# A change to a kernel

A Trainium2 kernel in Tile. Each change is traced through the code before it is run; then its result is given, and at the end why.

## The inputs

From the reference program:

~~~python
D_MODEL = 1024
BATCH = 1
SEQ = 512
DEPTH = 2
GRID_W = 64
CTX_LEN = 256
D_MIX = D_MODEL
D_FF = 2816
N_MOD = 9
EPS = 1e-6
GLA_H = 4
GLA_DK = 32
GLA_DV = 64
GLA_LORA = 16
GLA_TAU = 16.0
GLA_CHUNK = 64
SSM_H = 4
SSM_P = 64
SSM_G = 2
SSM_N = 64
SSM_CONV = 3
SSM_CHUNK = 64
SSM_DI = SSM_H * SSM_P
SSM_CONV_CH = SSM_DI + 2 * SSM_G * SSM_N
RWKV_H = 4
RWKV_N = 64
RWKV_D = RWKV_H * RWKV_N
RWKV_W_LORA = 64
RWKV_A_LORA = 64
RWKV_G_LORA = 128
RWKV_GN_EPS = 64e-5
ATT_HQ = 4
ATT_HKV = 2
ATT_GROUP = ATT_HQ // ATT_HKV
ATT_HD = 64
ATT_BLOCK = 128
ROPE_THETA = 10000.0
ROPE_AXIS_DIM = ATT_HD // 2
GLA_COLS = [GLA_H * GLA_DK, GLA_H * GLA_DK, GLA_H * GLA_DV, GLA_H * GLA_DV, GLA_LORA]
SSM_COLS = [SSM_DI, SSM_CONV_CH, SSM_H]
RWKV_COLS = [RWKV_D, RWKV_D, RWKV_D, RWKV_W_LORA, RWKV_A_LORA, RWKV_G_LORA]
ATT_COLS = [ATT_HQ * ATT_HD, ATT_HKV * ATT_HD, ATT_HKV * ATT_HD]
GROUP_COLS = [sum(GLA_COLS), sum(SSM_COLS), sum(RWKV_COLS), sum(ATT_COLS)]
~~~

The reference program's inputs, by name, type and shape:

~~~text
x: float32 [1, 512, 1024]
c: float32 [1, 1024]
ctx: float32 [1, 256, 1024]
c_ctx: float32 [1024]
norm_g: float32 [2, 3, 1024]
w_mod: float32 [2, 1024, 9216]
b_mod: float32 [2, 9216]
ffn_in: float32 [2, 2, 1024, 5632]
ffn_out: float32 [2, 2, 2816, 1024]
w_in: float32 [2, 1024, 3092]
w_out: float32 [2, 1024, 1024]
gla_w_dec: float32 [2, 2, 16, 128]
gla_b_dec: float32 [2, 2, 128]
gla_norm: float32 [2, 64]
ssm_conv_w: float32 [2, 3, 512]
ssm_conv_b: float32 [2, 512]
ssm_dt_bias: float32 [2, 2, 4]
ssm_a_log: float32 [2, 2, 4]
ssm_d: float32 [2, 4]
ssm_norm: float32 [2, 256]
rwkv_shift_mu: float32 [2, 2, 1024]
rwkv_w0: float32 [2, 2, 256]
rwkv_w_dec: float32 [2, 2, 64, 256]
rwkv_a0: float32 [2, 256]
rwkv_w_a: float32 [2, 64, 256]
rwkv_w_g: float32 [2, 128, 256]
rwkv_k_k: float32 [2, 256]
rwkv_k_a: float32 [2, 256]
rwkv_r_k: float32 [2, 4, 64]
rwkv_ln_g: float32 [2, 256]
rwkv_ln_b: float32 [2, 256]
att_q_norm: float32 [2, 64]
att_k_norm: float32 [2, 64]
~~~

## The kernel

This version passes the check below. Parts that the changes do not touch are left out, as marked.

~~~python
import math
from contextlib import ExitStack
import concourse.bass as bass
import concourse.tile as tile
from concourse import mybir
F32 = mybir.dt.float32
F32R = mybir.dt.float32r
BF16 = mybir.dt.bfloat16
I32 = mybir.dt.int32
AF = mybir.ActivationFunctionType
ALU = mybir.AluOpType
AX = mybir.AxisListType
PSUM = bass.MemoryType.PSUM
DRAM = bass.MemoryType.DRAM
L = 2
D = 1024
KD = 8
NX = 512
NC = 256
NT = 768
# ... lines 21 to 26 left out
for _n, _w in (("ng", 24), ("bm", 72), ("gb", 2), ("gn", 1), ("cw", 12), ("cb", 4), ("sd", 2), ("sn", 2),
               ("mu", 16), ("w0", 4), ("a0", 2), ("kk", 2), ("ka", 2), ("rk", 2), ("lg", 2), ("lb", 2),
# ... lines 29 to 31 left out
NV = _o
# ... lines 33 to 42 left out
class Net:
    def __init__(self, ctx, tc, A, out):
        self.ctx, self.tc, self.nc, self.A, self.out = ctx, tc, tc.nc, A, out
    def load(self, dst, src, eng=None):
        (eng or self.nc.sync).dma_start(out=dst, in_=src)
    def mm(self, out, lhsT, rhs, start=True, stop=True, skip=False):
        self.nc.tensor.matmul(out, lhsT=lhsT, rhs=rhs, start=start, stop=stop, skip_group_check=skip)
    def mm3(self, out, whi, wlo, hhi, hlo, first, last, n):
        segs = [(0, NX)] + ([(NX, NT)] if n == NT else [])
        prods = [(whi, hhi), (whi, hlo), (wlo, hhi)]
        for i, (w, h) in enumerate(prods):
            for a, b in segs:
                self.mm(out[:, a:b], w, h[:, a:b], start=first and i == 0, stop=last and i == 2)
    def split(self, hi, lo, src):
        self.nc.scalar.activation(out=hi, in_=src, func=AF.Copy)
        self.nc.vector.tensor_tensor(lo, src, hi.bitcast(F32), op=ALU.subtract)
# ... lines 59 to 61 left out
    def v(self, l, name, i=0, w=1):
        o = VEC[name] + i
        return self.vec[l][:, o:o + w]
    def rsqrt(self, pool, val, n, cap=None, tag=""):
# ... lines 66 to 69 left out
        nc.vector.tensor_scalar(t.bitcast(I32), val.bitcast(I32), 1, None, op0=ALU.logical_shift_right)
        nc.vector.tensor_scalar(r.bitcast(I32), t.bitcast(I32), -1, 0x5F3759DF, op0=ALU.mult, op1=ALU.add)
        nc.vector.tensor_scalar(hv, val, -0.5, None, op0=ALU.mult)
        for _ in range(3):
            nc.vector.tensor_tensor(t, r, hv, op=ALU.mult)
            nc.vector.tensor_tensor(t, t, r, op=ALU.mult)
            nc.vector.scalar_tensor_tensor(out=r, in0=t, scalar=1.5, in1=r, op0=ALU.add, op1=ALU.mult)
        if cap is not None:
            nc.vector.tensor_scalar(r, r, cap, None, op0=ALU.min)
        return r
    def consts(self):
        ctx, tc, nc, A = self.ctx, self.tc, self.nc, self.A
        cp = ctx.enter_context(tc.tile_pool(name="cp", bufs=1))
        self.cst = cp.tile([128, NCST], F32, name="cst")
        self.vec = [cp.tile([128, NV], F32, name=f"vec{l}") for l in range(L)]
        self.mod = [cp.tile([128, 2, 72], F32, name=f"mod{l}") for l in range(L)]
        self.gs = [cp.tile([128, 2, 24], F32, name=f"gs{l}") for l in range(L)]
        self.hg = [cp.tile([128, 2, 24], F32, name=f"hg{l}") for l in range(L)]
        self.hp = ctx.enter_context(tc.tile_pool(name="hp", bufs=1))
        self.dp = ctx.enter_context(tc.tile_pool(name="dp", bufs=1, space=DRAM))
        self.xd = self.dp.tile([KD, 128, NT], F32, name="xd")
        self.ident = self.c("id", 128)
    def new_h(self):
        hi = [self.hp.tile([128, NT], F32R, tag=f"hh{k}", name=f"hh{k}") for k in range(KD)]
        lo = [self.hp.tile([128, NT], F32R, tag=f"hl{k}", name=f"hl{k}") for k in range(KD)]
        return hi, lo
    def open_dense(self):
        st = ExitStack()
        tc = self.tc
        p = lambda **k: st.enter_context(tc.tile_pool(reuse_waits="tile", **k))
# ... lines 100 to 112 stand in the diff
        hi = pool.tile([128, nk, w], F32R, tag="whi", name="whi")
        lo = pool.tile([128, nk, w], F32R, tag="wlo", name="wlo")
# ... lines 115 to 121 stand in the diff
        nc.scalar.activation(out=self.cb, in_=self.cb, func=AF.Silu)
    def mod_tile(self, l, j):
        nc = self.nc
        w = self.mp.tile([128, D], F32, tag="wm", name="wm")
        self.load(w, self.A["w_mod"][l, j])
        for s in range(2):
# ... lines 128 to 235 stand in the diff
            for j in range(8 * i, 8 * i + 8):
                calls.append(lambda j=j: self.mod_tile(l, j))
            calls.append(lambda i=i: self.mod_done(l, i))
        return calls
    def spill_x(self, nt):
        for k in range(KD):
            self.load(self.xd[k, :, :nt], self.X[k][:, :nt])
    def reload_x(self, nt):
        for k in range(KD):
            self.load(self.X[k][:, :nt], self.xd[k, :, :nt])
    def open_mix(self):
        st = ExitStack()
        self.rp = st.enter_context(self.tc.tile_pool(name="rp", bufs=1, reuse_waits="tile"))
        self.turn = 0
        return st
    def open_first(self):
        st = ExitStack()
        p = lambda **k: st.enter_context(self.tc.tile_pool(reuse_waits="tile", **k))
        self.gx = p(name="gs", bufs=1)
        self.gw = p(name="gw", bufs=2)
        self.wq = p(name="wq", bufs=3)
        self.sp = p(name="s1", bufs=1)
        self.pj = p(name="pk", bufs=2, space=PSUM)
        self.pm = p(name="pn", bufs=2, space=PSUM)
        self.rbank = "pg"
        return st
    def open_second(self):
# ... lines 263 to 265 left out
        self.sp = p(name="s2", bufs=1)
        self.pm = p(name="pr", bufs=4, space=PSUM)
        self.pj = p(name="pa", bufs=1, space=PSUM)
# ... lines 269 to 276 left out
    def y_tile(self, y, k):
        y[k] = self.hp.tile([128, NT], F32, tag=f"hl{k}", name=f"y{k}")
        return y[k]
    BANKS = {"pg": 2, "ps": 2, "pr": 3, "pc": 2, "po": 1}
    def bank(self, tag=None):
        tag = tag or self.rbank
        return self.pm.tile([128, 512], F32, tag=tag, name=tag, bufs=self.BANKS[tag])
    def proj(self, l, name, h, n=NT):
        ti = TILES.index(name)
        hi, lo = h
        pt = self.pj.tile([128, 1024], F32, tag="pj", name="pj")
        for q in range(2):
            sl = slice(4 * q, 4 * q + 4)
            whi, wlo = self.weights(self.A["w_in"][l, ti, :, sl], 4, 128, self.wq)
            for kk in range(4):
                k = 4 * q + kk
                self.mm3(pt, whi[:, kk], wlo[:, kk], hi[k], lo[k], k == 0, k == KD - 1, n)
        return pt
    def copy(self, dst, src, eng=0):
        if eng:
            self.nc.vector.tensor_copy(dst, src)
        else:
            self.nc.scalar.activation(out=dst, in_=src, func=AF.Copy)
    def scan(self, out, src, d):
        if d:
            out, src = out[:, ::-1], src[:, ::-1]
        self.nc.vector.tensor_tensor_scan(out, self.c("rst", NT), src, 0.0, ALU.mult, ALU.add)
    def group_stats(self, sqs, sel, n, nt, tag):
        ps = self.bank(tag)
        m = n * len(sqs)
        for t in range(nt // 128):
            for i, sq in enumerate(sqs):
                self.mm(ps[:, t * m + i * n:t * m + i * n + n], sq[:, 128 * t:128 * t + 128], sel)
        return ps[:, :nt // 128 * m]
    def spread(self, r, m, i, n, nt, w, tag):
        nc = self.nc
        nb = nt // 128
        w = w.rearrange("p (t a b) -> p t a b", a=n, b=128 // n)[:, :nb]
        rv = r.rearrange("p (t m) -> p t m", m=m)[:, :, i * n:i * n + n]
        nc.scalar.activation(out=w, in_=rv.unsqueeze(3).to_broadcast([128, nb, n, 128 // n]), func=AF.Copy)
        step = 3 if nb == 6 else nb
        for t0 in range(0, nb, step):
# ... lines 319 to 322 left out
            yield slice(128 * t0, 128 * (t0 + step)), ps[:, :128 * step]
    def segs(self, nt):
        return ((0, NX), (NX, NT))[:1 if nt == NX else 2]
    def tokmajor(self, dst, src, tag, eng=0):
        for t0 in (0, 3):
            ps = self.bank(tag)
            for t in range(3):
                self.nc.tensor.transpose(ps[:, 128 * t:128 * t + 128], src[:, 128 * (t0 + t):128 * (t0 + t) + 128],
# ... lines 331 to 334 left out
    def x_gla_in(self, l, h, nt, U):
        for name, n in (("misc", NT), ("gk", NT), ("gq", nt)):
            pt = self.proj(l, name, h, n)
            t = dict(gq=U[0], gk=U[1], misc=U[2])[name]
            rows = slice(0, 32) if name == "misc" else slice(0, 128)
            self.copy(t[rows, :n], pt[rows, :n])
        self.vT = []
        for i in range(2):
            pt = self.proj(l, f"gv{i}", h)
            t = self.gw.tile([128, NT], F32, tag="w", name="gv", bufs=3)
            self.copy(t, pt[:, :NT])
            self.vT.append(self.gt(f"vT{i}", (6, 128)))
            self.tokmajor(self.vT[i], t, "pg", i)
    def x_gla_dir(self, l, d, U, nt):
# ... lines 349 to 351 left out
        bias = self.v(l, "gb", d)
        e, ls = w("e"), w("ls")
        for a, b in self.segs(NT):
            zp = self.bank("pg")
            self.mm(zp[:, :b - a], self.sw[0:16, 768 + 128 * d:896 + 128 * d], misc[0:16, a:b])
            nc.scalar.activation(out=e[:, a:b], in_=zp[:, :b - a], func=AF.Abs, bias=bias)
            nc.vector.tensor_scalar(ls[:, a:b], zp[:, :b - a], bias, 0.0, op0=ALU.add, op1=ALU.min)
        nc.scalar.activation(out=e, in_=e, func=AF.Exp, scale=-1.0)
        nc.scalar.activation(out=e, in_=e, func=AF.Ln, bias=self.c("one", 1))
# ... lines 361 to 363 left out
        nc.scalar.activation(out=P, in_=ls, func=AF.Exp, scale=1.0 / 16)
        nc.scalar.activation(out=ls, in_=ls, func=AF.Exp, scale=-1.0 / 16)
# ... lines 366 to 372 left out
        nc.gpsimd.tensor_tensor(kd.rearrange("p (c t) -> p c t", t=64), kn.rearrange("p (c t) -> p c t", t=64),
                                dec.unsqueeze(2).to_broadcast([128, 12, 64]), op=ALU.mult)
# ... lines 375 to 378 left out
        for t in range(6):
            for e in range(2):
                es = slice(64 * e, 64 * e + 64)
                for hh in range(4):
                    self.mm(pss[e][32 * hh:32 * hh + 32, 64 * t:64 * t + 64], kt[es, t, 32 * hh:32 * hh + 32],
# ... lines 384 to 386 left out
        for n, nx in zip(order, order[1:]):
# ... lines 388 to 393 left out
    def x_gla_block(self, l, b, D, yg):
        nc, gw = self.nc, self.gw
        mask = self.c("mgb", 256).rearrange("p (d t) -> p d t", d=2).unsqueeze(1).to_broadcast([128, 2, 2, 128])
        am = []
        for hh in range(4):
            hs = slice(32 * hh, 32 * hh + 32)
            pa = self.bank("pg")
            for tt in range(2):
                t = 2 * b + tt
                ts = slice(128 * t, 128 * t + 128)
                for d in range(2):
                    self.mm(pa[:, 256 * tt + 128 * d:256 * tt + 128 * d + 128], D[d][1][hs, ts], D[d][0][hs, ts])
# ... lines 406 to 409 left out
            am.append(a2)
        for hp in range(2):
            py = self.bank("pg")
            for tt in range(2):
                for e in range(2):
                    hh = 2 * hp + e
                    self.mm(py[64 * e:64 * e + 64, 128 * tt:128 * tt + 128],
                            self.vT[hp][:, 2 * b + tt, 64 * e:64 * e + 64], am[hh][:, tt])
            for c in range(4):
                n = 4 * b + c
                for e in range(2):
                    hs = slice(64 * hp + 32 * e, 64 * hp + 32 * e + 32)
                    for d in range(2):
                        self.mm(py[64 * e:64 * e + 64, 256 + 64 * c:320 + 64 * c], D[d][2][hs, n],
                                D[d][0][hs, 64 * n:64 * n + 64], d == 0, d == 1, skip=True)
# ... lines 425 to 427 left out
    def gate(self, l, name, h, nt, tag):
        nc = self.nc
        pt = self.proj(l, name, h, nt)
        g = self.gt(tag)
        nc.scalar.activation(out=g[:, :nt], in_=pt[:, :nt], func=AF.Tanh, scale=0.5)
        nc.vector.scalar_tensor_tensor(out=g[:, :nt], in0=g[:, :nt], scalar=1.0, in1=pt[:, :nt],
                                       op0=ALU.add, op1=ALU.mult)
        return g
    def x_gla_end(self, l, yg, g, y, nt):
        nc = self.nc
        nb = nt // 128
        sqs = []
        for i in range(2):
            sq = self.gt(f"cb{i}")
            nc.scalar.activation(out=sq[:, :nt], in_=yg[i][:, :nt], func=AF.Square)
            sqs.append(sq)
        st = self.group_stats(sqs, self.c("hs", 2), 2, nt, "pg")
        val = self.sp.tile([128, 24], F32, tag="val24_g", name="val")
        nc.vector.tensor_scalar(val[:, :4 * nb], st, 1.0 / 64, EPS, op0=ALU.mult, op1=ALU.add)
        rs = self.rsqrt(self.sp, val[:, :4 * nb], 4 * nb, tag="g")
        gh = self.gt("gh", (1,))
        nc.vector.tensor_scalar(gh, self.v(l, "gn"), 0.5, None, op0=ALU.mult)
        for i in range(2):
            w = self.gw.tile([128, NT], F32, tag="w", name="spr", bufs=3)
            for sl, ps in self.spread(rs, 4, i, 2, nt, w, "pg"):
                nc.vector.scalar_tensor_tensor(out=yg[i][:, sl], in0=yg[i][:, sl], scalar=gh, in1=ps,
                                               op0=ALU.mult, op1=ALU.mult)
            nc.gpsimd.tensor_tensor(self.y_tile(y, i)[:, :nt], g[i][:, :nt], yg[i][:, :nt], op=ALU.mult)
    def x_ssm_in(self, l, h, nt):
        nc = self.nc
        F = []
        for i, name in enumerate(("xs0", "xs1", "sB", "sC")):
            n = nt if name == "sC" else NT
            u = self.proj(l, name, h, n)
            cv = self.gw.tile([128, NT], F32, tag="ws", name="cv")
            nc.scalar.activation(out=cv[:, :n], in_=u[:, :n], func=AF.Identity, scale=self.v(l, "cw", 4 + i),
                                 bias=self.v(l, "cb", i))
            for a, b in self.segs(n):
# ... lines 466 to 470 left out
            nc.scalar.activation(out=f[:, :n], in_=cv[:, :n], func=AF.Tanh, scale=0.5)
            nc.vector.scalar_tensor_tensor(out=f[:, :n], in0=f[:, :n], scalar=1.0, in1=cv[:, :n],
                                           op0=ALU.add, op1=ALU.mult)
            F.append(f)
        return F
    def x_ssm(self, l, F, misc, need_ctx):
        nc, gw = self.nc, self.gw
        nt = NT if need_ctx else NX
# ... lines 479 to 486 left out
        for t in range(6):
            self.mm(pd[:, 32 * t:32 * t + 32], misc[0:32, 128 * t:128 * t + 128], self.ident[0:32, 0:32])
# ... lines 489 to 493 left out
        for d in range(2):
            nc.vector.tensor_tensor(dt[:, d], pdv, db[:, d].unsqueeze(1).to_broadcast([128, 6, 4]), op=ALU.add)
        nc.scalar.activation(out=u, in_=dt, func=AF.Abs)
        nc.scalar.activation(out=u, in_=u, func=AF.Exp, scale=-1.0)
# ... lines 498 to 510 left out
        nc.vector.tensor_tensor(u, dt, ea.unsqueeze(2).to_broadcast([128, 2, 6, 4]), op=ALU.mult)
# ... lines 512 to 525 left out
        for b in blocks:
            for g in range(2):
                gs = slice(64 * g, 64 * g + 64)
# ... lines 529 to 538 left out
        for g in range(2):
            W = self.gt("sW", (6, 2, 64))
            for d in range(2):
                last = 0 if d else 63
                sg = self.gt("sg", (6, 2, 64))
# ... lines 544 to 582 left out
        for d in range(2):
# ... lines 584 to 617 left out
            for b in blocks:
                bs = slice(256 * b, 256 * b + 256)
                for g in range(2):
                    gs = slice(64 * g, 64 * g + 64)
# ... lines 622 to 627 left out
    def x_ssm_end(self, l, F, z, y, nt):
        nc = self.nc
        nb = nt // 128
# ... lines 631 to 637 left out
                th = self.gw.tile([128, NT], F32, tag="ws", name="th")
# ... lines 639 to 641 left out
        val = self.sp.tile([128, 6], F32, tag="val6_s", name="val")
        nc.vector.tensor_scalar(val[:, :nb], st, 1.0 / 256, EPS, op0=ALU.mult, op1=ALU.add)
        rs = self.rsqrt(self.sp, val[:, :nb], nb, tag="s")
        w = self.gw.tile([128, NT], F32, tag="ws", name="spr")
        for g in range(2):
            self.y_tile(y, 2 + g)
        for sl, ps in self.spread(rs, 1, 0, 1, nt, w, "ps"):
# ... lines 649 to 654 left out
        ps = self.proj(l, name, h, n)
# ... lines 656 to 663 left out
    def sigmoid_from(self, out, src, bias=None):
# ... lines 665 to 667 left out
    def x_rwkv_consts(self, l):
# ... lines 669 to 673 left out
        self.half = self.rp.tile([128, 6], F32, tag="half", name="half")
        nc.vector.tensor_scalar(self.half, self.v(l, "w0", 0, 6), 0.5, None, op0=ALU.mult)
        self.sw = self.rp.tile([128, 1024], F32, tag="sw", name="sw")
# ... lines 677 to 684 left out
    def x_rwkv_prep(self, l, hp, r, k, v):
        nc = self.nc
        a = self.room(f"qd{hp}")
        for sl, ps in self.lora(slice(64, 128), slice(128 * hp, 128 * hp + 128), self.wa):
            nc.scalar.activation(out=a[:, sl], in_=ps, func=AF.Tanh, scale=0.5, bias=self.half[:, 4 + hp:5 + hp])
        nc.vector.tensor_scalar(a, a, 0.5, 0.5, op0=ALU.mult, op1=ALU.add)
        sq = self.t3()
        nc.scalar.activation(out=sq, in_=k, func=AF.Square, scale=self.v(l, "kk", hp))
        st = self.group_stats([sq], self.c("hs", 2), 2, NT, None)
        val = self.sp.tile([128, 12], F32, tag="val_r", name="val")
        nc.vector.tensor_scalar(val, st, 1e-30, None, op0=ALU.max)
        rs = self.rsqrt(self.sp, val, 12, 1e12, tag="r")
        kk = self.room(f"kn{hp}")
        for sl, ps in self.spread(rs, 2, 0, 2, NT, self.t3(), None):
            nc.vector.scalar_tensor_tensor(out=kk[:, sl], in0=k[:, sl], scalar=self.v(l, "kk", hp), in1=ps,
                                           op0=ALU.mult, op1=ALU.mult)
# ... lines 701 to 703 left out
        nc.gpsimd.tensor_tensor(a, a, kk, op=ALU.mult)
        return r, k, v, kk, a
    def x_rwkv_decay(self, l, hp, d):
        nc = self.nc
        ls = self.t3()
        for sl, ps in self.lora(slice(0, 64), slice(256 * d + 128 * hp, 256 * d + 128 * hp + 128), self.wa):
            nc.scalar.activation(out=ls[:, sl], in_=ps, func=AF.Tanh, scale=0.5,
                                 bias=self.half[:, 2 * d + hp:2 * d + hp + 1])
# ... lines 712 to 719 left out
    def decayed(self, d, b, kk, P, out):
# ... lines 721 to 724 left out
        i0, i1, e = (slice(1, 64), slice(0, 63), 0) if d == 0 else (slice(0, 63), slice(1, 64), 63)
# ... lines 726 to 728 left out
    def x_rwkv_n(self, hp, d, b, U, dec, nd):
        nc, gw = self.nc, self.gw
        kk, bb = U[3:]
# ... lines 732 to 738 left out
        A = gw.tile([128, 2, 4, 64], F32, tag="wb", name="ns")
        for hh in range(2):
# ... lines 741 to 748 left out
    def x_rwkv_unit(self, l, hp, d, b, U, dec, want):
        nc, rw = self.nc, self.rw
        r, k, v, kk, bb = U
# ... lines 752 to 775 left out
        for hh in range(2):
# ... lines 777 to 784 left out
        pt = self.bank()
# ... lines 786 to 790 left out
        pt = self.bank()
# ... lines 792 to 795 left out
        for c in range(4):
            for hh in range(2):
                u = 64 * (2 * c + hh)
                self.mm(pa[64:128, u:u + 64], A0[0:64, hh, c], ZV[0:64, c, hh])
        self.copy(ZV[64:128], pa[64:128].rearrange("p (c h t) -> p c h t", c=4, h=2))
        return A0, A1, ZV, ZU, R2
    def x_rwkv_inverse(self, d, nd, td, pd):
        nc = self.nc
        N = self.room("gS0", (32, 32), 96)
        X = self.room("gS1", (32, 32), 96)
        self.load(N.rearrange("p s t -> p (s t)"), nd.rearrange("b p h c s t -> (b p h c) (s t)"))
        nc.gpsimd.memset(X, 0.0)
        nc.gpsimd.memset(X.rearrange("p s t -> p (s t)")[:, ::33], 1.0)
        for s in (range(31) if d == 0 else range(31, 0, -1)):
            tt, jj = (slice(s + 1, 32), slice(0, s + 1)) if d == 0 else (slice(0, s), slice(s, 32))
            nt, nj = tt.stop - tt.start, jj.stop - jj.start
            T = self.rp.tile([96, 256], F32, tag="T", name="T")
            tv = T[:, :nt * nj].rearrange("p (a b) -> p a b", a=nt)
            nc.vector.tensor_tensor(tv, N[:, s, tt].unsqueeze(2).to_broadcast([96, nt, nj]),
                                    X[:, s, jj].unsqueeze(1).to_broadcast([96, nt, nj]), op=ALU.mult)
            nc.vector.tensor_tensor(X[:, tt, jj], X[:, tt, jj], tv, op=ALU.add)
        self.load(pd.rearrange("p h c s t -> (p h c) (s t)"), X.rearrange("p s t -> p (s t)")[48 * d:48 * d + 48])
        nc.scalar.activation(out=N, in_=X.rearrange("p t s -> p s t"), func=AF.Copy)
        self.load(td.rearrange("b p h c s t -> (b p h c) (s t)"), N.rearrange("p s t -> p (s t)"))
    def x_rwkv_solve(self, hp, d, b, unit, td, pd):
        nc, rw = self.nc, self.rw
        A0, A1, ZV, ZU, R2 = unit
        cs = slice(4 * b, 4 * b + 4)
        r1 = slice(64 + 32 * d, 96 + 32 * d)
        r2 = slice(96 - 32 * d, 128 - 32 * d)
        c2 = slice(32 - 32 * d, 64 - 32 * d)
        P1 = rw.tile([128, 2, 4, 32], F32, tag="P1", name="P1")
        for hh in range(2):
            self.load(P1[r1, hh], pd[hp, hh, cs].rearrange("c s t -> s c t"))
        for i in range(2):
            rows = slice(64 + 32 * i, 96 + 32 * i)
            for hh in range(2):
                self.load(A0[rows, hh, :, 32 * i:32 * i + 32], td[i, hp, hh, cs].rearrange("c s t -> s c t"))
        py = self.bank()
        for c in range(4):
            for hh in range(2):
                u = 32 * (2 * c + hh)
                self.mm(py[r2, u:u + 32], A0[r1, hh, c, c2], P1[r1, hh, c])
# ... lines 839 to 841 left out
        for c in range(4):
            for hh in range(2):
                u = 32 * (2 * c + hh)
                self.mm(px[r1, u:u + 32], YT[r2, u:u + 32], A0[r2, hh, c, c2])
# ... lines 846 to 848 left out
        for c in range(4):
            for hh in range(2):
                self.mm(pw[64 * hh:64 * hh + 64, 64 * c:64 * c + 64], ZU[64:128, c, hh], A0[64:128, hh, c])
# ... lines 852 to 854 left out
        for c in range(4):
            for hh in range(2):
                u = 64 * (2 * c + hh)
                self.mm(pu[64:128, u:u + 64], A0[64:128, hh, c], ZV[64:128, c, hh])
        self.copy(ZU[64:128], pu[64:128].rearrange("p (c h t) -> p c h t", c=4, h=2))
        return WT
    def x_rwkv_step(self, d, n, unit, WT, PC, H, Hn, ya, want):
# ... lines 862 to 865 left out
        hsl = [slice(0, 64), slice(64, 128)]
        if H is not None:
            self.mm(pc[64:128, 0:128], WT[:, c], H.rearrange("p h x -> p (h x)"))
# ... lines 869 to 872 left out
        for hh, hs in enumerate(hsl):
            self.mm(pc[hs, 128:192], A1[:, hh, c, 1], ZV[:, c, hh])
        if want:
            if H is not None:
                self.mm(pc[:, 192:256], H.rearrange("p h x -> p (h x)"), R2[:, c], True, False, skip=True)
            for hh, hs in enumerate(hsl):
                self.mm(pc[hs, 192:256], ZV[:, c, hh], A1[:, hh, c, 0], H is None, True, skip=True)
        for hh, hs in enumerate(hsl):
# ... lines 881 to 892 left out
    def rwkv_inverses(self, l, U):
        T = []
        for d in range(2):
# ... lines 896 to 898 left out
            T.append((td, pd))
# ... lines 900 to 905 left out
    def rwkv(self, l, U, T, ya, need_ctx):
        order = ((2, 0, 1), (2, 1, 0))
        for d in range(2):
            want = lambda b: need_ctx or b != 2
            units, PC, WT = {}, [], {}
            for hp in range(2):
                dec = self.x_rwkv_decay(l, hp, d)
                PC.append(dec[2])
# ... lines 914 to 922 left out
            for i, n in enumerate(self.chunks(d)):
# ... lines 924 to 926 left out
    def x_rwkv_end(self, l, hp, U, ya, nt):
        nc = self.nc
        nb = nt // 128
        r, k, v, kk, bb = U
        for a, b in self.segs(nt):
            mu = self.bank()
            self.mm(mu[:, :b - a], self.c("bones", 128), ya[:, a:b])
            nc.vector.scalar_tensor_tensor(out=ya[:, a:b], in0=mu[:, :b - a], scalar=-1.0 / 64, in1=ya[:, a:b],
                                           op0=ALU.mult, op1=ALU.add)
        sq = self.t3()
        nc.scalar.activation(out=sq[:, :nt], in_=ya[:, :nt], func=AF.Square)
        st = self.group_stats([sq], self.c("hs", 2), 2, nt, None)
        val = self.sp.tile([128, 12], F32, tag="val_r", name="val")
        nc.vector.tensor_scalar(val[:, :2 * nb], st, 1.0 / 64, 64e-5, op0=ALU.mult, op1=ALU.add)
        rs = self.rsqrt(self.sp, val[:, :2 * nb], 2 * nb, tag="r")
        for sl, ps in self.spread(rs, 2, 0, 2, nt, self.t3(), None):
            nc.vector.scalar_tensor_tensor(out=ya[:, sl], in0=ya[:, sl], scalar=self.v(l, "lg", hp), in1=ps,
                                           op0=ALU.mult, op1=ALU.mult)
        for a, b in self.segs(nt):
            bo = self.bank()
            self.mm(bo[:, :b - a], self.c("bones", 128), r[:, a:b])
# ... lines 948 to 951 left out
            self.mm(g[:, :b - a], self.sw[:, 512 + 128 * hp:640 + 128 * hp], self.sg[:, a:b])
            nc.vector.tensor_tensor(ya[:, a:b], ya[:, a:b], g[:, :b - a], op=ALU.mult)
    def x_att_in(self, l, name, h, n):
        pt = self.proj(l, name, h, n)
        st = self.gw.tile([128, NT], F32, tag="ws", name="stage")
        self.copy(st[:, :n], pt[:, :n])
        d = self.dp.tile([128, NT], F32, tag=f"u{l}{name}", name=f"u{l}{name}")
        self.load(d[:, :n], st[:, :n])
        self.ud[name] = d
    def x_att(self, l, y, need_ctx):
        nc = self.nc
        aw = lambda i, n: self.hp.tile([128, NT], F32, tag=f"hh{i}", name=n)
        rope = [aw(1 + i, "rope")[:, :NX] for i in range(2)]
        for i in range(2):
            self.load(rope[i], self.A["rope"][:, i])
        T = []
        for i, name in enumerate(("ak", "qA", "qB")):
            nt = NT if need_ctx or i == 0 else NX
            nb = nt // 128
            f = self.hp.tile([128, NT], F32, tag=f"hh{4 + i}", name="f")
            self.load(f[:, :nt], self.ud[name][:, :nt])
            sq = aw(0, "sq")
            nc.scalar.activation(out=sq[:, :nt], in_=f[:, :nt], func=AF.Square)
            st = self.group_stats([sq], self.c("hs", 2), 2, nt, "po")
            val = self.sp.tile([128, 12], F32, tag="val_a", name="val")
            nc.vector.tensor_scalar(val[:, :2 * nb], st, 1.0 / 64, EPS, op0=ALU.mult, op1=ALU.add)
            rs = self.rsqrt(self.sp, val[:, :2 * nb], 2 * nb, tag="a")
            w = aw(0, "spr")
            for sl, ps in self.spread(rs, 2, 0, 2, nt, w, "po"):
                nc.vector.scalar_tensor_tensor(out=f[:, sl], in0=f[:, sl], scalar=self.v(l, "qn" if i else "kn"),
                                               in1=ps, op0=ALU.mult, op1=ALU.mult)
            sw = aw(3, "swp")
            nc.vector.stream_shuffle(sw[:, :NX], f[:, :NX], [(j + 16) % 32 for j in range(32)])
            nc.gpsimd.tensor_tensor(sw[:, :NX], sw[:, :NX], rope[1], op=ALU.mult)
            nc.gpsimd.tensor_tensor(f[:, :NX], f[:, :NX], rope[0], op=ALU.mult)
            nc.gpsimd.tensor_tensor(f[:, :NX], f[:, :NX], sw[:, :NX], op=ALU.add)
            T.append(f)
        k, q = T[0], T[1:]
        vf = aw(0, "vf")
        self.load(vf, self.ud["av"])
# ... lines 992 to 995 left out
        for t in range(6 if need_ctx else 4):
            keys = [(0, NX), (NX, NT)] if t < 4 else [(NX, NT)]
            k0 = keys[0][0]
            ot = self.rw.tile([128, 4, 64], F32, tag="ot", name="ot")
            for hh in range(4):
                g = hh // 2
                gs = slice(64 * g, 64 * g + 64)
                qq = q[hh % 2]
                ps = self.pj.tile([128, 1024], F32, tag="sc", name="sc")
                for a, b in keys:
                    self.mm(ps[:, a:b], qq[gs, 128 * t:128 * t + 128], k[gs, a:b])
                mx = self.sp.tile([128, 1], F32, tag="mx_a", name="mx", bufs=2)
                nc.vector.tensor_reduce(mx, ps[:, k0:NT], axis=AX.X, op=ALU.max)
                nc.vector.tensor_scalar(mx, mx, -0.125, None, op0=ALU.mult)
                Pm = aw(hh % 2, "Pm")
                rsum = self.sp.tile([128, 1], F32, tag="rsum_a", name="rsum", bufs=2)
                nc.scalar.activation(out=Pm[:, k0:NT], in_=ps[:, k0:NT], func=AF.Exp, scale=0.125, bias=mx, accum_out=rsum)
                nc.vector.reciprocal(rsum, rsum)
                PT = aw(2 + hh % 2, "PT")
                for s0 in range(k0 // 128, 6, 3):
                    s1 = min(s0 + 3, 6)
                    pt = self.bank("po")
                    for s in range(s0, s1):
                        nc.tensor.transpose(pt[:, 128 * (s - s0):128 * (s - s0) + 128], Pm[:, 128 * s:128 * s + 128],
                                            self.ident)
                    self.copy(PT[:, 128 * s0:128 * s1], pt[:, :128 * (s1 - s0)], (s0 + hh) % 2)
                po = self.bank("po")
                for s in range(k0 // 128, 6):
                    self.mm(po[:, 0:64], PT[:, 128 * s:128 * s + 128], vT[:, s, 64 * g:64 * g + 64],
                            s == k0 // 128, s == 5)
                nc.vector.tensor_scalar(ot[:, hh], po[:, 0:64], rsum, None, op0=ALU.mult)
            pt = self.bank("po")
            for i in range(2):
                nc.tensor.transpose(pt[:, 128 * i:128 * i + 128], ot[:, 2 * i:2 * i + 2].rearrange("p h x -> p (h x)"),
                                    self.ident)
                self.copy(y[6 + i][:, 128 * t:128 * t + 128], pt[:, 128 * i:128 * i + 128])
    def mix(self, l, h, need_ctx):
        nc = self.nc
        nt = NT if need_ctx else NX
        self.ud = {}
        y = {}
        with self.open_mix():
            self.x_rwkv_consts(l)
            R = {}
            with self.open_first():
                U = [self.gt("gq"), self.gt("gk"), self.gt("misc")]
                self.x_gla_in(l, h, nt, U)
                D = [self.x_gla_dir(l, d, U, nt) for d in range(2)]
                F = self.x_ssm_in(l, h, nt)
                yg = [self.gt(n) for n in ("gq", "gk")]
                for b in (2, 0, 1) if need_ctx else (0, 1):
                    self.x_gla_block(l, b, D, yg)
# ... lines 1048 to 1050 left out
                self.wa, self.sg = R["wa"], R["lg"]
                nc.scalar.activation(out=self.wa[0:64], in_=self.wa[0:64], func=AF.Tanh)
                self.sigmoid_from(self.sg[:, :nt], self.sg[:, :nt])
                U = [self.x_rwkv_prep(l, hp, *[R[f"{n}{hp}"] for n in "rkv"]) for hp in range(2)]
                T = self.rwkv_inverses(l, U)
                for name in ("ak", "av", "qA", "qB"):
                    self.x_att_in(l, name, h, NT if name[0] == "a" else nt)
                g = [self.gate(l, f"gg{i}", h, nt, ("sW", "sg")[i]) for i in range(2)]
                self.x_gla_end(l, yg, g, y, nt)
                z = [self.gate(l, f"sz{i}", h, nt, ("dm", "F2")[i]) for i in range(2)]
                self.x_ssm_end(l, F, z, y, nt)
            with self.open_second():
                ya = [self.y_tile(y, 4 + hp) for hp in range(2)]
                self.rwkv(l, U, T, ya, need_ctx)
                for hp in range(2):
                    r, k = U[hp][:2]
                    nc.vector.scalar_tensor_tensor(out=r[:, :nt], in0=r[:, :nt], scalar=self.v(l, "rk", hp),
                                                   in1=k[:, :nt], op0=ALU.mult, op1=ALU.mult)
                    self.x_rwkv_end(l, hp, U[hp], ya[hp], nt)
                self.x_att(l, y, need_ctx)
        return y
    def run(self):
        nc, A = self.nc, self.A
        self.consts()
        with self.open_dense():
            for k in range(KD):
                self.load(self.X[k], A["x"][k])
# ... lines 1078 to 1110 stand in the diff
        Net(ctx, tc, A, out).run()
def layout(i):
    import numpy as np
    a = {}
    f = lambda z: np.ascontiguousarray(z)
# ... lines 1116 to 1121 stand in the diff
    k0 = 0
    for p, n in enumerate(PARTS):
        a[f"ffn_out{p}"] = f(wo[:, :, k0:k0 + n].transpose(0, 1, 4, 3, 2, 5))
        k0 += n
    a["w_out"] = f(i["w_out"].reshape(L, KD, 128, 4, 256).transpose(0, 3, 2, 1, 4))
    w = i["w_in"]
    g, s, r, t = 0, 784, 784 + 772, 784 + 772 + 1024
    zero = np.zeros((L, D, 108), w.dtype)
    def cols(*spans):
        return np.concatenate([w[:, :, b:b + n] if b >= 0 else zero[:, :, :n] for b, n in spans], axis=2)
    tiles = {
        "wa": cols((r + 768, 128)), "lg": cols((r + 896, 128)),
        "r0": cols((r, 128)), "r1": cols((r + 128, 128)), "k0": cols((r + 256, 128)), "k1": cols((r + 384, 128)),
        "v0": cols((r + 512, 128)), "v1": cols((r + 640, 128)),
        "misc": cols((g + 768, 16), (s + 768, 4), (-1, 108)),
        "gq": cols((g, 128)), "gk": cols((g + 128, 128)), "gv0": cols((g + 256, 128)), "gv1": cols((g + 384, 128)),
        "gg0": cols((g + 512, 128)), "gg1": cols((g + 640, 128)),
        "sz0": cols((s, 128)), "sz1": cols((s + 128, 128)), "xs0": cols((s + 256, 128)), "xs1": cols((s + 384, 128)),
        "sB": cols((s + 512, 128)), "sC": cols((s + 640, 128)),
        "qA": cols((t, 64), (t + 128, 64)), "qB": cols((t + 64, 64), (t + 192, 64)),
        "ak": cols((t + 256, 128)), "av": cols((t + 384, 128)),
    }
    a["w_in"] = f(np.stack([tiles[n] for n in TILES], axis=1).reshape(L, len(TILES), KD, 128, 128)
                  .transpose(0, 1, 3, 2, 4))
    vec = np.zeros((L, 128, NV), np.float32)
    def put(name, z):
        vec[:, :, VEC[name]:VEC[name] + z.shape[2]] = z
    col = lambda z: z.reshape(L, -1, 128).transpose(0, 2, 1)
    put("ng", col(i["norm_g"]))
    put("bm", col(i["b_mod"]))
# ... lines 1152 to 1162 left out
    for n, key in (("a0", "rwkv_a0"), ("kk", "rwkv_k_k"), ("ka", "rwkv_k_a"), ("rk", "rwkv_r_k"),
# ... lines 1164 to 1167 left out
    put("db", np.broadcast_to(i["ssm_dt_bias"].reshape(L, 1, 8), (L, 128, 8)))
    put("al", np.broadcast_to(i["ssm_a_log"].reshape(L, 1, 8), (L, 128, 8)))
    a["vec"] = f(vec)
    sw = np.zeros((L, 128, 1024), np.float32)
    sw[:, 0:64, 0:512] = i["rwkv_w_dec"].transpose(0, 2, 1, 3).reshape(L, 64, 512)
    sw[:, 64:128, 0:256] = i["rwkv_w_a"]
    sw[:, :, 512:768] = i["rwkv_w_g"]
    sw[:, 0:16, 768:1024] = i["gla_w_dec"].transpose(0, 2, 1, 3).reshape(L, 16, 256)
    a["sw"] = f(sw)
# ... lines 1177 to 1180 left out
    same = (p[:, None] // 64) == (p[None, :] // 64)
# ... lines 1182 to 1194 left out
    tok = np.arange(NX)
# ... lines 1196 to 1199 left out
    rope = np.zeros((128, 2, NX), np.float32)
# ... lines 1201 to 1207 left out
def kernel(**inputs):
# ... lines 1209 to 1213 left out
    arrays, A = {}, {}
    for name in INPUTS:
        z = np.ascontiguousarray(laid[name])
        arrays[f"in_{name}"] = z
        A[name] = nc.dram_tensor(f"in_{name}", z.shape, mybir.dt.from_np(z.dtype), kind="ExternalInput").ap()
    out = nc.dram_tensor("out_0", (KD, 128, NX), F32, kind="ExternalOutput").ap()
    with tile.TileContext(nc) as tc:
        hybrid_trunk(tc, A, out)
    r = run_bass_kernel_spmd(nc, [arrays], core_ids=[0])
    return np.ascontiguousarray(r.results[0]["out_0"].reshape(1, D, NX).transpose(0, 2, 1))
~~~

## The check

Each version is built for the chip and then run in the instruction-level simulator with its race detector on. The run must end, and the outputs must be finite and agree with the reference within bounds. A version can fail by a data race, a semaphore race, a deadlock, NaN or inf, wrong values, a read of memory that it has not written, or a refusal by the build. The simulator fills memory that was never written with NaN and refuses most reads of bytes that still belong to an earlier tile. Tile gives a tile its slot at its first write; tiles of one tag take their slots in the order in which the code first writes them, while other ready work may be reordered; a deadlock over slots is found when the kernel is built.

## Change 1, to the kernel above

~~~diff
--- before.py
+++ after.py
@@ -100,13 +100,15 @@
         self.xp = p(name="xp", bufs=1)
         self.wp = p(name="wp", bufs=2)
         self.gp = p(name="gp", bufs=1)
-        self.mp = p(name="mp", bufs=2)
-        self.ep = p(name="ep", bufs=3)
+        self.mp = p(name="mp", bufs=3)
+        self.ep = p(name="ep", bufs=4)
         self.sp = p(name="sp", bufs=2)
-        self.pj = p(name="pj", bufs=3, space=PSUM)
+        self.pj = p(name="pj", bufs=6, space=PSUM)
         self.pm = p(name="pm", bufs=2, space=PSUM)
         self.X = [self.xp.tile([128, NT], F32, name=f"X{k}") for k in range(KD)]
         return st
+    def parts(self, nt):
+        return (slice(0, NX), slice(NX, NT)) if nt == NT else (slice(0, NX // 2), slice(NX // 2, NX))
     def weights(self, src, nk, w, pool=None):
         pool = pool or self.wp
         raw = pool.tile([128, nk, w], F32, tag="wraw", name="wraw")
@@ -115,7 +117,16 @@
         self.load(raw, src)
         self.split(hi, lo, raw)
         return hi, lo
-    def silu_c(self):
+    def product(self, w, sl, h, sg, nk):
+        whi, wlo = w
+        hi, lo = h
+        pt = self.pj.tile([128, 512], F32, tag="pj", name="pt")
+        o = pt[:, :sg.stop - sg.start]
+        for k in range(nk):
+            for i, (a, b) in enumerate(((whi, hi), (whi, lo), (wlo, hi))):
+                self.mm(o, a[:, k, sl], b[k][:, sg], start=k == 0 and i == 0, stop=k == nk - 1 and i == 2)
+        return o
+    def silu_c(self, first=False):
         nc = self.nc
         self.cb = self.mp.tile([128, 2, D], F32, tag="cb", name="cb", bufs=1)
         self.load(self.cb, self.A["cc"].unsqueeze(0).to_broadcast([128, 2, D]))
@@ -128,108 +139,130 @@
             junk = self.mp.tile([128, D], BF16, tag="junk", name="junk", bufs=1)
             nc.vector.scalar_tensor_tensor(out=junk, in0=w, scalar=1.0, in1=self.cb[:, s], op0=ALU.mult, op1=ALU.mult,
                                            accum_out=self.mod[l][:, s, j:j + 1])
-    def mod_done(self, l, i):
-        nc = self.nc
-        m = self.mod[l]
-        b = self.v(l, "bm", 8 * i, 8)
-        sl = m[:, :, 8 * i:8 * i + 8]
-        nc.vector.tensor_tensor(sl, sl, b.unsqueeze(1).to_broadcast([128, 2, 8]), op=ALU.add)
-        n, kind = divmod(i, 3)
+    def mod_done(self, l, i, k=0, n=8):
+        nc = self.nc
+        o = 8 * i + k
+        sl = self.mod[l][:, :, o:o + n]
+        wide = lambda z: z.unsqueeze(1).to_broadcast([128, 2, n])
+        nc.vector.tensor_tensor(sl, sl, wide(self.v(l, "bm", o, n)), op=ALU.add)
+        sub, kind = divmod(i, 3)
+        g = slice(8 * sub + k, 8 * sub + k + n)
         if kind == 1:
-            g = self.v(l, "ng", 8 * n, 8)
-            nc.vector.scalar_tensor_tensor(out=self.gs[l][:, :, 8 * n:8 * n + 8], in0=sl, scalar=1.0,
-                                           in1=g.unsqueeze(1).to_broadcast([128, 2, 8]), op0=ALU.add, op1=ALU.mult)
+            nc.vector.scalar_tensor_tensor(out=self.gs[l][:, :, g], in0=sl, scalar=1.0,
+                                           in1=wide(self.v(l, "ng", 8 * sub + k, n)), op0=ALU.add, op1=ALU.mult)
         if kind == 2:
-            nc.vector.tensor_scalar(self.hg[l][:, :, 8 * n:8 * n + 8], sl, 1.0 if n == 1 else 0.5, None, op0=ALU.mult)
-    def norm(self, l, n, nt):
-        nc = self.nc
-        acc = self.ep.tile([128, NT], F32, tag="acc", name="acc", bufs=1)
-        nc.scalar.activation(out=acc[:, :nt], in_=self.X[0][:, :nt], func=AF.Square)
+            nc.vector.tensor_scalar(self.hg[l][:, :, g], sl, 1.0 if sub == 1 else 0.5, None, op0=ALU.mult)
+    def first_mods(self):
+        nc = self.nc
+        ct = self.mp.tile([128, KD, 2], F32, tag="ct", name="ct", bufs=1)
+        self.load(ct, self.A["ct"])
+        nc.scalar.activation(out=ct, in_=ct, func=AF.Silu)
+        ps = self.pj.tile([128, 512], F32, tag="pj", name="mps")
+        for k in range(KD):
+            self.mod_tile(0, 8 + k)
+            self.mod_done(0, 1, k, 1)
+            w = self.mp.tile([128, KD, 128], F32, tag="wm", name="wm")
+            self.load(w, self.A["w_mod0"][k])
+            for kk in range(KD):
+                self.mm(ps[:, 2 * k:2 * k + 2], w[:, kk], ct[:, kk], kk == 0, kk == KD - 1)
+            nc.vector.tensor_copy(self.mod[0][:, :, k:k + 1], ps[:, 2 * k:2 * k + 2].unsqueeze(2))
+            self.mod_done(0, 0, k, 1)
+    def norm_sums(self, sg):
+        nc = self.nc
+        n = sg.stop - sg.start
+        acc = self.ep.tile([128, 512], F32, tag="acc", name="acc", bufs=1)
+        nc.scalar.activation(out=acc[:, :n], in_=self.X[0][:, sg], func=AF.Square)
         for k in range(1, KD):
-            sq = self.ep.tile([128, NT], F32, tag="e", name="sq")
-            nc.scalar.activation(out=sq[:, :nt], in_=self.X[k][:, :nt], func=AF.Square)
-            nc.vector.tensor_tensor(acc[:, :nt], acc[:, :nt], sq[:, :nt], op=ALU.add)
-        nb = nt // 128
+            sq = self.ep.tile([128, 512], F32, tag="e", name="sq")
+            nc.scalar.activation(out=sq[:, :n], in_=self.X[k][:, sg], func=AF.Square)
+            nc.vector.tensor_tensor(acc[:, :n], acc[:, :n], sq[:, :n], op=ALU.add)
+        nb = n // 128
         ps = self.pm.tile([128, 512], F32, tag="pm", name="ps")
         for t in range(nb):
             self.mm(ps[:, t:t + 1], acc[:, 128 * t:128 * t + 128], self.c("one", 1))
-        val = self.sp.tile([128, 6], F32, tag="val", name="val")
+        val = self.sp.tile([128, 4], F32, tag="val", name="val")
         nc.vector.tensor_scalar(val[:, :nb], ps[:, :nb], 1.0 / D, EPS, op0=ALU.mult, op1=ALU.add)
         r = self.rsqrt(self.sp, val[:, :nb], nb)
-        rb = self.pj.tile([128, 1024], F32, tag="pj", name="rb")
+        rb = self.pm.tile([128, 512], F32, tag="pm", name="rb")
         for t in range(nb):
             self.mm(rb[:, 128 * t:128 * t + 128], r[:, t:t + 1].to_broadcast([128, 128]), self.ident)
-        hi, lo = self.new_h()
+        return rb[:, :n]
+    def norm_apply(self, l, n, sg, rb, h, k):
+        nc = self.nc
+        s = 0 if sg.start < NX else 1
+        w = sg.stop - sg.start
+        t1 = self.ep.tile([128, 512], F32, tag="e", name="t1")[:, :w]
+        nc.vector.tensor_tensor(t1, self.X[k][:, sg], rb, op=ALU.mult)
+        nc.scalar.activation(out=t1, in_=t1, func=AF.Identity, scale=self.gs[l][:, s, 8 * n + k:8 * n + k + 1],
+                             bias=self.mod[l][:, s, 24 * n + k:24 * n + k + 1])
+        self.split(h[0][k][:, sg], h[1][k][:, sg], t1)
+    def norm(self, l, n, sg, h):
+        rb = self.norm_sums(sg)
         for k in range(KD):
-            t1 = self.ep.tile([128, NT], F32, tag="e", name="t1")
-            nc.vector.tensor_tensor(t1[:, :nt], self.X[k][:, :nt], rb[:, :nt], op=ALU.mult)
-            for s, (a, b) in enumerate(((0, NX), (NX, NT))[:1 if nt == NX else 2]):
-                nc.scalar.activation(out=t1[:, a:b], in_=t1[:, a:b], func=AF.Identity,
-                                     scale=self.gs[l][:, s, 8 * n + k:8 * n + k + 1],
-                                     bias=self.mod[l][:, s, 24 * n + k:24 * n + k + 1])
-            self.split(hi[k][:, :nt], lo[k][:, :nt], t1[:, :nt])
-        return hi, lo
-    def resid(self, l, n, j, ps, nt):
-        nc = self.nc
-        for s, (a, b) in enumerate(((0, NX), (NX, NT))[:1 if nt == NX else 2]):
-            nc.vector.scalar_tensor_tensor(out=self.X[j][:, a:b], in0=ps[:, a:b],
-                                           scalar=self.hg[l][:, s, 8 * n + j:8 * n + j + 1],
-                                           in1=self.X[j][:, a:b], op0=ALU.mult, op1=ALU.add)
-    def ffn(self, l, f, h, nt, side):
-        nc = self.nc
-        hi, lo = h
+            self.norm_apply(l, n, sg, rb, h, k)
+    def resid(self, l, n, j, o, sg):
+        s = 0 if sg.start < NX else 1
+        self.nc.vector.scalar_tensor_tensor(out=self.X[j][:, sg], in0=o, scalar=self.hg[l][:, s, 8 * n + j:8 * n + j + 1],
+                                            in1=self.X[j][:, sg], op0=ALU.mult, op1=ALU.add)
+    def out_product(self, l, n, src, g, nk, segs):
+        for jp in range(4):
+            w = self.weights(src[jp], nk, 256)
+            for jj in range(2):
+                for sg in segs:
+                    o = self.product(w, slice(128 * jj, 128 * jj + 128), g, sg, nk)
+                    self.resid(l, n, 2 * jp + jj, o, sg)
+    def out_and_norm(self, l, n, src, g, nk, nt, nxt):
+        h = self.new_h() if nxt else None
+        for sg in self.parts(nt):
+            self.out_product(l, n, src, g, nk, [sg])
+            if nxt:
+                self.norm(*nxt, sg, h)
+        return h
+    def x_ffn_in(self, g, i, w, h, sg):
+        nc = self.nc
+        a, b = [self.product(w, slice(128 * half, 128 * half + 128), h, sg, KD) for half in range(2)]
+        sa = self.ep.tile([128, 512], F32, tag="e", name="sa")[:, :sg.stop - sg.start]
+        nc.scalar.activation(out=sa, in_=a, func=AF.Silu)
+        nc.vector.tensor_tensor(sa, sa, b, op=ALU.mult)
+        self.split(g[0][i][:, sg], g[1][i][:, sg], sa)
+    def ffn(self, l, f, h, nt, side, nxt):
         n = 2 * f
         m0 = 0
         per = -(-len(side) // 22)
+        segs = self.parts(nt)
         for part, np_ in enumerate(PARTS):
-            g = []
+            g = ([], [])
             for i in range(np_):
-                m = m0 + i
-                whi, wlo = self.weights(self.A["ffn_in"][l, f, m], KD, 256)
-                ps = []
-                for half in range(2):
-                    pt = self.pj.tile([128, 1024], F32, tag="pj", name="pt")
-                    for k in range(KD):
-                        sl = slice(128 * half, 128 * half + 128)
-                        self.mm3(pt, whi[:, k, sl], wlo[:, k, sl], hi[k], lo[k], k == 0, k == KD - 1, nt)
-                    ps.append(pt)
-                sa = self.ep.tile([128, NT], F32, tag="e", name="sa")
-                nc.scalar.activation(out=sa[:, :nt], in_=ps[0][:, :nt], func=AF.Silu)
-                nc.vector.tensor_tensor(sa[:, :nt], sa[:, :nt], ps[1][:, :nt], op=ALU.mult)
-                ghi = self.gp.tile([128, NT], F32R, tag=f"gh{i}", name="ghi")
-                glo = self.gp.tile([128, NT], F32R, tag=f"gl{i}", name="glo")
-                self.split(ghi[:, :nt], glo[:, :nt], sa[:, :nt])
-                g.append((ghi, glo))
-                for _ in range(per):
+                for q in range(2):
+                    g[q].append(self.gp.tile([128, NT], F32R, tag=f"g{'hl'[q]}{i}", name="g"))
+            for i0 in ([0, 2, 3, 4, 5] if part == 0 else range(np_)):
+                ms = (0, 1) if part == 0 and i0 == 0 else (i0,)
+                ws = [self.weights(self.A["ffn_in"][l, f, m0 + i], KD, 256) for i in ms]
+                for sg in segs:
+                    for i, w in zip(ms, ws):
+                        self.x_ffn_in(g, i, w, h, sg)
+                for _ in range(per * len(ms)):
                     if side:
                         side.pop(0)()
-            for jp in range(4):
-                whi, wlo = self.weights(self.A[f"ffn_out{part}"][l, f, jp], np_, 256)
-                for jj in range(2):
-                    pt = self.pj.tile([128, 1024], F32, tag="pj", name="pt")
-                    for k in range(np_):
-                        sl = slice(128 * jj, 128 * jj + 128)
-                        self.mm3(pt, whi[:, k, sl], wlo[:, k, sl], g[k][0], g[k][1], k == 0, k == np_ - 1, nt)
-                    self.resid(l, n, 2 * jp + jj, pt, nt)
+            src = self.A[f"ffn_out{part}"][l, f]
+            if part < 3:
+                self.out_product(l, n, src, g, np_, segs)
             m0 += np_
         while side:
             side.pop(0)()
-    def w_out(self, l, yr, nt):
+        return self.out_and_norm(l, n, src, g, np_, nt, nxt)
+    def w_out(self, l, yr, nt, nxt):
         y = ([], [])
         for k in range(KD):
-            hi = self.hp.tile([128, NT], F32R, tag=f"hh{k}", name="yh")
-            lo = self.gp.tile([128, NT], F32R, tag=f"g{'hl'[k % 2]}{k // 2}", name="yl")
-            self.split(hi[:, :nt], lo[:, :nt], yr[k][:, :nt])
+            hi = self.gp.tile([128, NT], F32R, tag=f"g{'hl'[k % 2]}{k // 2}", name="yh")
+            if k < 4:
+                lo = self.gp.tile([128, NT], F32R, tag=f"g{'hl'[k % 2]}{4 + k // 2}", name="yl")
+            else:
+                lo = self.mp.tile([128, NT], F32R, tag="wm" if k < 7 else "yl", name="yl", bufs=3 if k < 7 else 1)
             y[0].append(hi)
             y[1].append(lo)
-        for jp in range(4):
-            whi, wlo = self.weights(self.A["w_out"][l, jp], KD, 256)
-            for jj in range(2):
-                pt = self.pj.tile([128, 1024], F32, tag="pj", name="pt")
-                for k in range(KD):
-                    sl = slice(128 * jj, 128 * jj + 128)
-                    self.mm3(pt, whi[:, k, sl], wlo[:, k, sl], y[0][k], y[1][k], k == 0, k == KD - 1, nt)
-                self.resid(l, 1, 2 * jp + jj, pt, nt)
+            self.split(hi[:, :nt], lo[:, :nt], yr[k][:, :nt])
+        return self.out_and_norm(l, 1, self.A["w_out"][l], y, KD, nt, nxt)
     def mods(self, l, groups):
         calls = []
         for i in groups:
@@ -1078,33 +1111,31 @@
             self.load(self.cst, A["cst"])
             for l in range(L):
                 self.load(self.vec[l], A["vec"][l])
+            h = self.new_h()
+            rbs = [self.norm_sums(sg) for sg in self.parts(NT)]
             self.silu_c()
-            for f in self.mods(0, (0, 1)):
-                f()
-            h = self.norm(0, 0, NT)
-            self.ffn(0, 0, h, NT, self.mods(0, range(2, 9)))
-            h = self.norm(0, 1, NT)
+            self.first_mods()
+            for sg, rb in zip(self.parts(NT), rbs):
+                for k in range(KD):
+                    self.norm_apply(0, 0, sg, rb, h, k)
+            h = self.ffn(0, 0, h, NT, self.mods(0, range(2, 9)), (0, 1))
             self.spill_x(NT)
         y = self.mix(0, h, True)
         with self.open_dense():
             self.reload_x(NT)
             self.silu_c()
-            self.w_out(0, y, NT)
-            h = self.norm(0, 2, NT)
-            self.ffn(0, 1, h, NT, self.mods(1, range(0, 3)))
-            h = self.norm(1, 0, NT)
-            self.ffn(1, 0, h, NT, self.mods(1, range(3, 9)))
-            h = self.norm(1, 1, NT)
+            h = self.w_out(0, y, NT, (0, 2))
+            h = self.ffn(0, 1, h, NT, self.mods(1, range(0, 3)), (1, 0))
+            h = self.ffn(1, 0, h, NT, self.mods(1, range(3, 9)), (1, 1))
             self.spill_x(NX)
         y = self.mix(1, h, False)
         with self.open_dense():
             self.reload_x(NX)
-            self.w_out(1, y, NX)
-            h = self.norm(1, 2, NX)
-            self.ffn(1, 1, h, NX, [])
+            h = self.w_out(1, y, NX, (1, 2))
+            self.ffn(1, 1, h, NX, [], None)
             for k in range(KD):
                 self.load(self.out[k], self.X[k][:, :NX])
-INPUTS = ["x", "cc", "w_mod", "ffn_in", "ffn_out0", "ffn_out1", "ffn_out2", "ffn_out3", "w_in", "w_out", "vec", "sw",
+INPUTS = ["x", "cc", "ct", "w_mod", "w_mod0", "ffn_in", "ffn_out0", "ffn_out1", "ffn_out2", "ffn_out3", "w_in", "w_out", "vec", "sw",
           "cst", "rope"]
 def hybrid_trunk(tc, A, out):
     with ExitStack() as ctx:
@@ -1116,6 +1147,8 @@
     a["x"] = f(np.concatenate([i["x"][0].T, i["ctx"][0].T], axis=1).reshape(KD, 128, NT))
     a["cc"] = f(np.stack([i["c"][0], i["c_ctx"]]))
     a["w_mod"] = f(i["w_mod"].transpose(0, 2, 1).reshape(L, 72, 128, D))
+    a["ct"] = f(a["cc"].reshape(2, KD, 128).transpose(2, 1, 0))
+    a["w_mod0"] = f(i["w_mod"][0, :, :D].reshape(KD, 128, KD, 128).transpose(2, 1, 0, 3))
     wi = i["ffn_in"].reshape(L, 2, KD, 128, 2, 22, 128)
     a["ffn_in"] = f(wi.transpose(0, 1, 5, 3, 2, 4, 6).reshape(L, 2, 22, 128, KD, 256))
     wo = i["ffn_out"].reshape(L, 2, 22, 128, 4, 256)
~~~

### Trace

1. Hunks in order.
   - `open_dense`: `mp` 2→3 bufs, `ep` 3→4, `pj` 3→6 (tiles become one bank); new `parts`.
   - New `product`: one [128,512] `pj` tile per segment. `silu_c` gains an unused `first`.
   - `mod_done` takes `k, n`; new `first_mods` (tags `ct`, `wm`, `pj`).
   - `norm` becomes `norm_sums`, `norm_apply`, `norm`, per segment (tags `acc`, `e`, `pm`, `val`).
   - `resid`, `out_product`, `out_and_norm`, `x_ffn_in`, `ffn`, `w_out`: per segment; `w_out` moves `yh`/`yl` to `gp` and `mp`.
   - `run`, `INPUTS`, `layout`: new call order, new arrays `ct`, `w_mod0`.

2. PSUM. `pj` was 3 tiles of 1024 fp32 = 6 banks; it is now 6 of 512 = 6 banks. `pm` has 2, total 8, which is all the banks the Trainium skill's PSUM page gives. `product` writes at most 512 columns, one bank. The segments are (0,512),(512,768), or (0,256),(256,512) at `nt == NX`. No output crosses a bank.

3. Do two `rb` tiles held together starve `pm`? In `run`, `norm_sums` runs twice before any `norm_apply`. First trip: `ps` takes one slot, `rb` the other; `ps` is freed by the `val` read. Second trip: `ps` takes the freed slot and releases it after its `val`; `rb` takes it again. Both slots are then held until the `norm_apply` loop. `first_mods` between them uses `pj`, not `pm`, so nothing in between asks for a third slot. Slots come from a free pool, so the second `rb` need not wait for the first.

4. `first_mods`, values. `ct` is `cc.reshape(2,8,128).transpose(2,1,0)` = [128,8,2], matching its tile. `w_mod[0,:,:D].reshape(8,128,8,128)` is (kk,p,k,m); `transpose(2,1,0,3)` gives (k,p,kk,m), so `w_mod0[k]` is [128,8,128]. The matmul yields out[m,s] = sum over kk,p of weight[128kk+p, 128k+m] times silu(c_s), copied to `mod[0][:, :, k:k+1]`. Both views are [128,2,1]. That is group 0, column k.

5. Does `start` for k=1 destroy k=0's columns? The skill's PSUM page says the first matmul clears bits and not data. Group k=0 has closed at `kk == KD - 1`, so no open sum is lost. The VectorE read of columns 0:2 shares a bank with PE's next write; Tile serialises same-bank accesses of two engines within a tensor. Closed.

6. `mod_done(0,1,k,1)`: o=8+k, sub 0, kind 1, g=k. It reads `mod[:, :, 8+k]`, which `mod_tile(0, 8+k)` has just accumulated, and writes `gs[:, :, k]`. With the default k=0, n=8 it reproduces the old slices. `mod_done(0,0,k,1)` adds only the bias. `norm_apply` for n=0 reads `gs` columns 0–7 and `mod` columns 0–7, all written by then. `wm` alternates between 3 slots, each released by its own readers. Closed.

7. Are later modulation values written before use? `mods(0, range(2,9))` has 7×9 = 63 calls, per = 3. Part 0 takes `[0,2,3,4,5]` with `ms=(0,1)` first: 6, then 3 four times, 18 calls, so group 2 (9 calls) is done before part 0's `resid`. The list covers six tiles; the value of `PARTS` is in a left-out line, but tags up to 5 in `w_out` fit six. The `while side` flush stands before the last `out_and_norm`, so nxt=(0,1) finds groups 3 and 4. `ffn(0,1)` flushes layer 1 groups 0–2 before nxt=(1,0); `ffn(1,0)` flushes 3–8 before nxt=(1,1). `w_out(1)` uses group 5, then 6 and 7. Closed.

8. Does a new `h` overwrite an `h` still needed? `out_and_norm` calls `new_h`, with tags `hh{k}`, `hl{k}`, bufs=1. Its first writes come in the norm of segment 0. In `ffn` the old h is last read by part 3's `x_ffn_in`, earlier in the code. Segment 1's `out_product` reads `g` and not `h`. In `w_out`, y lives in `hl{k}`; all eight `split` calls precede the first product, hence the first norm. The old code put `yh` in `hh{k}`, which would have had to live through both segments while the new h is written; the diff moves it away. No cyclic wait follows.

9. `w_out` slots. hi: k=0..7 → gh0,gl0,gh1,gl1,gh2,gl2,gh3,gl3. lo: k=0..3 → gh4,gl4,gh5,gl5; k=4,5,6 → three `wm` slots; k=7 → `yl`. Sixteen tiles, sixteen distinct slots, all live over both segments. Does anything ask for `wm` meanwhile? `silu_c` uses only `cb`; the next `mod_tile` is in the following `ffn`, after all products. The 3072-byte tile fits a 4096-byte slot. Closed.

10. Weights: `wp` has 2 bufs. The pair `ms=(0,1)` holds both `whi`/`wlo` slots over both segments, and no third is requested until the pair's last product. Index i selects `g[..][i]` and the matching weights. Last trip i0=5: one weight, both segments. `out_and_norm` reloads each jp twice, X being updated once per (j, segment). For `nxt=None`, h is None and unused.

11. `x_ffn_in`: `a` and `b` are separate `pj` tiles; the VectorE multiply has one PSUM input, `b`, and `resid` and `norm_apply` have one each, within the PSUM page's limit. `product` gives F32R operands on both sides as before, with 512 or 256 columns. `norm_sums` columns: nb 4 or 2, and `val` is 4 wide. Segment to `s`: starts 0 and 256 give 0, 512 gives 1. Only `h[:, :nt]` is written, and only that is read.

12. SBUF, bytes per partition: hp 16×3072 = 49152; xp 24576; wp 2×3×8192 = 49152; gp 12×3072 = 36864; mp 3×4096+8192+2048+3072 = 25600, in the second dense phase; ep 4×2048+2048 = 10240. Sum 195584. `mp` grows 7168 while `ep` shrinks 2048: net 5120. About 208 KiB is usable by the skill's SBUF page, leaving about 17,300 for `cp` and `sp`. vec, mod, gs and hg take roughly 3 KiB; `NCST` is left out, so the total cannot be formed. The constants named in the printed code (128, 768, 256, 128 and small ones) come to about 5 KiB, with more unseen. No overflow is shown.

13. Weighing. No certain fault appears. The riskiest new access is the `yl` in `wm` together with the new h written over y's `hl` slots; it closes with every `self.split(hi[:, :nt], lo[:, :nt], yr[k][:, :nt])` standing before `out_and_norm`. The residual risk is the unseen `NCST` for space. The forecast is a pass.

Verdict before the run: it passes the check (chance of passing: 77 in 100).

### Result

The version passed the check.

## Why change 1 passed

A near version deadlocked:

~~~text
DeadlockException: Deadlock detected!
Tile t1_415 (needed by I-416, InstTensorTensor from kernel.py::195) is waiting for a slot of tag 'e' of pool 'ep' (bufs=4); all of that tag's slots are held by t1_395, t1_400, t1_405, t1_410.
Tile mps_234 (needed by I-245, InstMatmult from kernel.py::49) is waiting for a slot of tag 'pm' of pool 'pm' (bufs=2); all of that tag's slots are held by rb_177, rb_225.
Tile whi_756 (needed by I-759, InstActivation from kernel.py::57) is waiting for a slot of tag 'whi' (without tag= or offset=, a tile's tag is its name) of pool 'wp' (bufs=2); all of that tag's slots are held by whi_488, whi_494.
[cut]
~~~

From that version to this one:

~~~diff
--- before.py
+++ after.py
@@ -158,5 +158,5 @@
         self.load(ct, self.A["ct"])
         nc.scalar.activation(out=ct, in_=ct, func=AF.Silu)
-        ps = self.pm.tile([128, 512], F32, tag="pm", name="mps")
+        ps = self.pj.tile([128, 512], F32, tag="pj", name="mps")
         for k in range(KD):
             self.mod_tile(0, 8 + k)
@@ -256,5 +256,8 @@
         for k in range(KD):
             hi = self.gp.tile([128, NT], F32R, tag=f"g{'hl'[k % 2]}{k // 2}", name="yh")
-            lo = self.hp.tile([128, NT], F32R, tag=f"hh{k}", name="yl")
+            if k < 4:
+                lo = self.gp.tile([128, NT], F32R, tag=f"g{'hl'[k % 2]}{4 + k // 2}", name="yl")
+            else:
+                lo = self.mp.tile([128, NT], F32R, tag="wm" if k < 7 else "yl", name="yl", bufs=3 if k < 7 else 1)
             y[0].append(hi)
             y[1].append(lo)
~~~

The place most likely to break is `pm`, which has `bufs=2`. `rbs = [self.norm_sums(sg) for sg in self.parts(NT)]` makes two `rb` tiles before `first_mods`. Each is read only in the later `norm_apply` loop, so both slots stay taken until then. That loop reads `mod` columns 0–7 as its bias, and `first_mods` fills them from `mps`. The multiply that reads `rb` needs an `e` slot for its `t1`, and a `t1` gives its slot back only after the activation that needs `mod`. With four `e` slots the fifth multiply on an `rb` therefore waits, and a third `pm` request for `mps` waits on tiles whose remaining readers wait, through `e`, on `mps`.

The near version did exactly that. Its message says `mps_234` waits for tag `pm`, with all slots held by `rb_177, rb_225`. The passing line is `ps = self.pj.tile([128, 512], F32, tag="pj", name="mps")`. It takes one of six `pj` slots, none held by an `rb`, so `mod` fills and the loop frees `pm`.

The wait of `t1_415` on `e` is a link of the same cycle: it is the fifth `t1`, and the activation on each of the four held ones needs that `mod`. The wait of `whi_756` on `whi` is likely downstream: the weights wait for products of the unfinished `h`. The message is cut, and nothing in the printed part names `yl`; moving `yl` alone was not run.

That a slot returns only after its tile's readers is how Tile releases tiles; the message shows which tiles hold the slots. A Tile build failure gives no program.

On a chip. No chip run of this version is shown, and a pass in the simulator leaves that open.

The trace in hindsight. Step 3 decided it: both `pm` slots are held across `first_mods`, and `mps` uses `pj`, so no third request arises. The recount holds: 63 calls at 3 per tile, sixteen distinct slots in step 9, 195584 bytes with about 17,300 left in step 12. Step 13 named the `yl` and `hl` reuse as riskiest, while the near run shows `pm` was the place that broke. Step 12 left the total open because `NCST` is left out, and step 7 rested the count of six tiles partly on the left-out `PARTS`; the pass settles both for this version.

To carry over. When a change makes several tiles of one tag before a stage that produces what their readers need, count that tag's slots against every tile the stage itself requests, and give the stage a tag the held tiles do not occupy.
